# A change to a kernel

A Trainium2 kernel in raw Bass for eight cores. Each change is traced through the code before it is run; then its result is given, and at the end why.

## The inputs

From the reference program:

~~~python
D_MODEL = 1024
BATCH = 4
SEQ = 4096
DEPTH = 1
ATTN_HEADS = 4
ATTN_HEAD_DIM = 64
ATTN_WIDTH = ATTN_HEADS * 2 * ATTN_HEAD_DIM
CONV_WIDTH = D_MODEL // 2
CONV_K = 3
Q_BLOCK = 128
NORM_EPS = 1e-6
LAMBDA_PARAM_STD = 0.1
IN_SPLITS = (
    ATTN_WIDTH,
    ATTN_WIDTH,
    ATTN_WIDTH,
    ATTN_WIDTH,
    CONV_WIDTH,
    CONV_WIDTH,
    CONV_WIDTH,
    CONV_WIDTH,
    D_MODEL,
    D_MODEL,
)
IN_COLS = sum(IN_SPLITS)
kernel_name = "hybrid_diffattn_shortconv_gated_merge"
def setup_inputs(seed: int = 0) -> dict:
    key = jax.random.key(seed)
    ks = jax.random.split(key, 16)
    f32 = jnp.float32
    nrm = lambda k, shape, s: jax.random.normal(k, shape, f32) * s
    return {
        "x": nrm(ks[0], (BATCH, SEQ, D_MODEL), 1.0),
        "w_in": nrm(ks[1], (DEPTH, D_MODEL, IN_COLS), D_MODEL ** -0.5),
        "lambda_q1": nrm(ks[2], (DEPTH, ATTN_HEAD_DIM), LAMBDA_PARAM_STD),
        "lambda_k1": nrm(ks[3], (DEPTH, ATTN_HEAD_DIM), LAMBDA_PARAM_STD),
        "lambda_q2": nrm(ks[4], (DEPTH, ATTN_HEAD_DIM), LAMBDA_PARAM_STD),
        "lambda_k2": nrm(ks[5], (DEPTH, ATTN_HEAD_DIM), LAMBDA_PARAM_STD),
        "subln_gain": 1.0 + nrm(ks[6], (DEPTH, 2 * ATTN_HEAD_DIM), 0.02),
        "conv_w": nrm(ks[7], (DEPTH, CONV_K, CONV_WIDTH), CONV_K ** -0.5),
        "w_attn_o": nrm(ks[8], (DEPTH, ATTN_WIDTH, D_MODEL), ATTN_WIDTH ** -0.5),
        "w_conv_o": nrm(ks[9], (DEPTH, CONV_WIDTH, D_MODEL), CONV_WIDTH ** -0.5),
        "b_merge": nrm(ks[10], (DEPTH, 2 * D_MODEL), 0.01),
        "w_out": nrm(ks[11], (DEPTH, D_MODEL, D_MODEL), D_MODEL ** -0.5),
        "g_pre": 1.0 + nrm(ks[12], (DEPTH, D_MODEL), 0.02),
        "g_post": 1.0 + nrm(ks[13], (DEPTH, D_MODEL), 0.02),
    }
~~~

## The kernel

This version passes the check below. Parts that the changes do not touch are left out, as marked.

~~~python
import contextlib
import math
import ml_dtypes
import numpy as np
import concourse.bass as bass
import concourse.mybir as mybir
from concourse.bass_utils import run_bass_kernel_spmd
F32 = mybir.dt.float32
BF16 = mybir.dt.bfloat16
AF = mybir.ActivationFunctionType
ALU = mybir.AluOpType
D = 1024
KC = 8
NT = 4096
NOWN = 2048
NB = 16
EPS = 1e-6
LAM_INIT = 0.8 - 0.6 * math.exp(-0.3 * 0)
SLOPES = [2.0 ** (-8.0 * (i + 1) / 4) for i in range(4)]
# ... lines 20 to 30 stand in the diff
BACKLOG = 3.5
AHEAD_MAX = 0.5
CONV_LAG = 1
TAP_RANK = 5
JOIN_LEAD = 0.35
KQ_QUOTA = 1.0
BLOCKS = []
for t_ in range(4):
# ... lines 39 to 44 stand in the diff
    def diag(dl, place=None):
        return [(4 * s + dl, [(qb, qb if place is None else place) for qb in range(dl, 4)], True)]
# ... lines 47 to 53 left out
GROUPS = [(s, h) for one, two in ((3, 0), (2, 1)) for h in range(4) for s in (one, two)]
S_ORDER = [3, 0, 2, 1]
UNITS = []
for g_, (s_, h_) in enumerate(GROUPS):
# ... lines 58 to 60 left out
NG = len(GROUPS)
# ... lines 62 to 65 left out
    return sum(len(cols) for _, cols, _ in UNITS[n][3])
def exp_calls(p):
    n, kds = PIECES[p]
    _, s, h, segs, _, _ = UNITS[n]
    at = {}
    for j, cols, _ in segs:
        for qb, cb in cols:
            at[cb] = float(SLOPES[h] * 256.0 * (j - (4 * s + qb if h == 0 else 4 * s + 1.5)))
    runs = []
    for cb in sorted(at):
# ... lines 76 to 83 left out
    _, s, h, segs, first, _ = UNITS[n]
    order = []
    for j, cols, dg in segs:
        for k, (qb, cb) in enumerate(cols):
# ... lines 88 to 95 left out
    waiting, more, steps, quota = [], [], [[] for _ in range(NBLK)], 0.0
    for n in range(NBLK):
        kd, i = BLOCKS[n]
# ... lines 99 to 118 left out
KQ_EARLY = [x for step in KQ_STEPS for x in step]
KQ_LATE = late_tiles(KQ_EARLY)
# ... lines 121 to 129 stand in the diff
    lag = {"pe": 0.22, "act": 0.13, "dve": 0.13, "pool": 0.15}
    end = {}
# ... lines 132 to 134 left out
        end[item] = clock[eng] + lag[eng]
# ... lines 136 to 143 left out
    conv = []
    for q in range(16 + CONV_LAG):
        if q < 16:
            conv += ([("halo", q // 4)] if q % 4 == 0 else []) + [("cc", q // 4, q % 4), ("cx", q // 4, q % 4)]
# ... lines 148 to 159 stand in the diff
    vec = []
# ... lines 161 to 170 left out
    def av_of_group(g):
# ... lines 172 to 177 stand in the diff
        if kq:
            w = KQ_RING.get((kq[0][1], kq[0][4]))
# ... lines 180 to 193 left out
    while True:
# ... lines 195 to 198 left out
        now = clock[eng]
# ... lines 200 to 361 left out
        if eng == "dve":
            for item in vec:
                kind = item[0]
                rank = 5
                cost = 0.7
# ... lines 367 to 373 stand in the diff
                        need += [("gate", x[1] - NZ, 3)]
                    if x[0] == "zc" and 4 * x[1] + x[2] >= 2:
# ... lines 376 to 442 left out
            kind = item[0]
            if kind == "out":
                x = sides[item[1]]
# ... lines 446 to 451 stand in the diff
                elif x[0] == "cx":
# ... lines 453 to 464 left out
            elif kind == "copy_v":
                vec += [("lsum", item[1])] + [("comb", item[1], qb) for qb in range(4)]
# ... lines 467 to 474 stand in the diff
            continue
        for item in pool_q:
# ... lines 477 to 492 left out
        item, cost = ready[0][1:]
# ... lines 494 to 502 left out
        self.engine = engine
        self.seen = {}
    def wait_ge(self, sem, value):
        if self.seen.get(id(sem), 0) < value:
            self.seen[id(sem)] = value
            self.engine.wait_ge(sem, value)
def build_program():
    nc = bass.Bass("TRN2", target_bir_lowering=False)
# ... lines 511 to 517 stand in the diff
    lamv = din("lamv", [1, 256])
# ... lines 519 to 525 stand in the diff
    fsc_d = din("fsc", [128, 8])
    fone_d = din("fone", [128, 16], BF16)
# ... lines 528 to 530 left out
    side_at = {x: i for i, x in enumerate(SIDES)}
# ... lines 532 to 535 left out
    for item in order["pe"]:
        if item[0] in ("av", "avm"):
# ... lines 538 to 548 left out
    with contextlib.ExitStack() as st:
        K = 1024
        ARENA_BYTES = 212736
        arena = st.enter_context(nc.sbuf_tensor("arena", [128, ARENA_BYTES // 2], BF16))
        psum = st.enter_context(nc.psum_tensor("psum", [128, 8, 512], F32))
        def reg(off, nbytes, dt):
            assert off + nbytes <= ARENA_BYTES, (off, nbytes)
            a = arena[:, off // 2:(off + nbytes) // 2]
            return a.bitcast(F32) if dt == F32 else a
        def bank(b):
            return psum[:, b, :]
        def bank_bf16(b):
            return psum[:, b, :].bitcast(BF16)
        o = 0
        def take(n):
            nonlocal o
            r = o
            o += (n + 63) // 64 * 64
            return r
        identb = reg(take(256), 256, BF16)
        mask = reg(take(1024), 1024, BF16).rearrange("p (a q) -> p a q", a=4)
        fsc = reg(take(64), 32, F32)
        fone = reg(take(64), 32, BF16)
        gainb = reg(take(512), 512, F32)
        lamt = reg(take(1024), 1024, F32)
        small = reg(take(512), 512, F32)
        cw = reg(take(48), 48, F32)
        bm = reg(take(64), 64, F32)
# ... lines 577 to 589 stand in the diff
        V = reg(v_off, 33280, BF16).rearrange("p (j h e) -> p j h e", j=32, h=4)
        kt_off = take(32 * K)
        KT = [reg(kt_off + h * 8 * K, 8 * K, BF16) for h in range(4)]
        qt_off = take(16 * K)
        QT = [reg(qt_off + h * 4 * K, 4 * K, BF16) for h in range(4)]
        gattnT = reg(qt_off, 16 * K, BF16).rearrange("p (h t) -> p h t", h=4)
        pt_off = take(12 * K)
        oraw_off = take(2 * 2 * K)
        oraw = [reg(oraw_off + i * 2 * K, 2 * K, F32).rearrange("p (q e) -> p q e", q=4) for i in range(2)]
        gat_off = take(2 * K)
        gat = [reg(gat_off + i * K, K, BF16).rearrange("p (q e) -> p q e", q=4) for i in range(2)]
        att_t = reg(take(1024), 1024, F32)
        spare_off = take(4 * K)
# ... lines 603 to 618 stand in the diff
        wz_off = take(8 * K)
# ... lines 620 to 638 left out
        S_EPSD = small[:, 0:1]
# ... lines 640 to 647 left out
        S_LL = [small[:, 48 + 8 * i:56 + 8 * i] for i in range(2)]
# ... lines 649 to 666 stand in the diff
        d_wq = [sem(f"wq_landed{h}") for h in range(4)]
        d_const = sem("consts_landed")
# ... lines 669 to 671 left out
        d_wo = sem("wo_landed")
# ... lines 673 to 688 stand in the diff
        s_kq = sem("keys_stored")
        s_ones = sem("ones_columns_set")
# ... lines 691 to 701 left out
        s_comb = sem("maps_combined")
# ... lines 703 to 709 stand in the diff
        s_tanh = sem("side_tanh")
# ... lines 711 to 730 left out
        H = 16 * NBLK
# ... lines 732 to 746 stand in the diff
            if what == "k":
                c0 = (kd * 4 + t) * 512
# ... lines 749 to 758 left out
        def partner_keys_used(t):
            return max(k for k, x in enumerate(KQ_EARLY) if x[0] == "k" and x[1:3] == (1, t)) + 1
# ... lines 761 to 791 stand in the diff
            engine.dma_start(out=lamt, in_=lamv.partition_broadcast(128)).then_inc(d_const, 16)
# ... lines 793 to 808 stand in the diff
                if n < NB:
                    if n >= NOS:
                        sp.wait_ge(s_oadd, n - NOS + 1)
                    engine.dma_start(out=xres[n % NOS], in_=x_perm[OUT[n] * 128:(OUT[n] + 1) * 128, :]).then_inc(d_xres[n % NOS], 16)
# ... lines 813 to 823 left out
            for b in range(NOS):
                sp.wait_ge(d_out[b], 16 * len(range(b, NB - 1, NOS)))
            sp.wait_ge(d_last[0], 16)
# ... lines 827 to 866 stand in the diff
                else:
# ... lines 868 to 885 stand in the diff
                    for b in range(8 * t + 4 * kd, 8 * t + 4 * kd + 4):
# ... lines 887 to 933 left out
            def side_step(i, k):
# ... lines 935 to 946 left out
                elif x[0] == "z":
                    s, h = GROUPS[x[1]]
                    pe.wait_ge(d_wz, 16)
                    qb = k // 2
                    for kc in range(4 * (k % 2), 4 * (k % 2) + 4):
# ... lines 952 to 957 stand in the diff
                    for kc in range(KC):
                        mm = engine.matmul(bank(bk)[:, 32 * k:32 * k + 32], lhsT=ring[w % NR][:, kc, :], rhs=hTh[:, kc, :],
# ... lines 960 to 983 left out
            for m in range(NM):
# ... lines 985 to 1007 left out
                for br, half in ((0, gattnT), (1, gconvT)):
                    if m >= 2:
                        pe.wait_ge(s_mprod, 2 * (m - 2) + br + 1)
# ... lines 1011 to 1018 stand in the diff
# ... lines 1019 to 1026 left out
            for n in range(NB):
# ... lines 1028 to 1035 left out
                for half in range(2):
                    for j in range(KC):
                        mm = engine.matmul(bank(b0 + half), lhsT=yT[:, j, i * 128:(i + 1) * 128], rhs=wo[:, j, half * 512:(half + 1) * 512],
                                           start=(j == 0), stop=(j == KC - 1))
# ... lines 1040 to 1064 stand in the diff
                    engine.activation(out=S_E2, in_=S_S2, func=AF.Exp).then_inc(s_lamexp, 1)
                for what, kd, t, h in KQ_STEPS[n]:
                    act.wait_ge(s_kqmm, tile + 1)
                    engine.copy(out=kq_dst(what, kd, t, h), in_=bank(4 + tile % 4)).then_inc(s_kq, 1)
# ... lines 1069 to 1129 left out
            i = OUT[n]
# ... lines 1131 to 1191 stand in the diff
                    engine.tensor_scalar(out=cw, in0=cw, scalar1=0.5, scalar2=None, op0=ALU.mult).then_inc(s_scaled, 1)
                    engine.tensor_scalar(out=bm, in0=bm, scalar1=0.5, scalar2=None, op0=ALU.mult).then_inc(s_scaled, 1)
                    ve.wait_ge(s_lamexp, 2)
                    engine.tensor_tensor(out=S_NLAM, in0=S_E2, in1=S_E1, op=ALU.subtract).then_inc(s_lam, 1)
# ... lines 1196 to 1210 left out
            def take_side(i):
                x = SIDES[i]
                bk = SIDE_BANK[i]
# ... lines 1214 to 1219 stand in the diff
                    if g >= NZ:
                        ve.wait_ge(s_gate, 4 * (g - NZ) + 4)
                    engine.scalar_tensor_tensor(out=sz[g % NZ].rearrange("p b n -> p (b n)"), in0=tt[tanh_slot(x)], scalar=1.0, in1=bank(bk),
                                                op0=ALU.add, op1=ALU.mult).then_inc(s_out, 1)
# ... lines 1224 to 1268 left out
                engine.scalar_tensor_tensor(out=gconvT[:, c, S_ORDER[t] * 512:(S_ORDER[t] + 1) * 512], in0=tt[tanh_slot(("zc", c, t))], scalar=1.0, in1=zr[t % 2],
                                            op0=ALU.add, op1=ALU.mult).then_inc(s_cgate, 1)
# ... lines 1271 to 1301 left out
            def head_mean(g):
# ... lines 1303 to 1306 left out
                engine.tensor_scalar(out=S_MS[ob], in0=S_MS[ob], scalar1=1.0 / 128, scalar2=EPS, op0=ALU.mult, op1=ALU.add).then_inc(s_ms, 1)
            def head_gate(g, qb):
                ob = g % 2
# ... lines 1310 to 1316 stand in the diff
                ve.wait_ge(s_out, side_at["z", g] + 1)
                gv = gainb.unsqueeze(1).broadcast_to([128, 4, 128])
                engine.tensor_tensor(out=sz[g % NZ], in0=sz[g % NZ], in1=gv, op=ALU.mult).then_inc(s_zgain, 1)
# ... lines 1320 to 1382 left out
            for half in range(2):
                cols = slice(half * 512, half * 512 + 512)
                engine.scalar_tensor_tensor(out=ostage[b][:, cols], in0=ostage[b][:, cols], scalar=rsf[:, n:n + 1], in1=xres[b][:, cols],
                                            op0=ALU.mult, op1=ALU.add).then_inc(s_tail, 1)
        def gpsimd_program(engine):
# ... lines 1388 to 1407 stand in the diff
                src = w_y[src[1]] if isinstance(src, tuple) else w_chunk[src]
                engine.dma_start(out=ring[w % NR], in_=src.rearrange("p (a b) -> p a b", a=KC)).then_inc(d_ring[w % NR], 16)
# ... lines 1410 to 1434 left out
                        last_tile = [i for i, x in enumerate(SIDES) if x[0] == "kq" and KQ_RING.get((x[1], x[4])) == w - NR][-1]
# ... lines 1436 to 1484 left out
def kernel(x, w_in, lambda_q1, lambda_k1, lambda_q2, lambda_k2, subln_gain, conv_w,
# ... lines 1486 to 1497 left out
    lamv = np.concatenate([f32(lambda_q1)[0], f32(lambda_k1)[0], f32(lambda_q2)[0], f32(lambda_k2)[0]]).reshape(1, 256)
# ... lines 1499 to 1505 stand in the diff
    shared = dict(w_chunk=w_chunk, w_wide=w_wide, w_y=w_y, wo_r=wo_r, lamv=lamv, gsub=gsub, cw=cw, bm=bm, gpre=gpre, gpost=gpost,
                  identb=identb)
    per_r = []
# ... lines 1509 to 1512 left out
        mask = bf(np.concatenate([tri, tri, other, other], axis=1))
# ... lines 1514 to 1519 left out
        per_r.append((mask, f.reshape(128, 8), np.ascontiguousarray(np.stack([hi, lo], axis=3).reshape(128, 16))))
    in_maps = []
    for c in range(8):
        b, r = c // 2, c % 2
        xb = x[b].reshape(32, 128, D)
        x_perm = np.ascontiguousarray(np.concatenate([xb[r::2], xb[1 - r::2]], axis=0).reshape(NT, D))
        x_halo = np.zeros((NB, 2, D), dtype=np.float32)
        for i in range(NB):
# ... lines 1528 to 1534 stand in the diff
    out = np.empty_like(x)
# ... lines 1536 to 1539 left out
~~~

## The check

Each version is built for the chip and then run in the instruction-level simulator with its race detector on. The run must end, and the outputs must be finite and agree with the reference within bounds. A version can fail by a data race, a semaphore race, a deadlock, NaN or inf, wrong values, a read of memory that it has not written, or a refusal by the build. The simulator fills memory that was never written with NaN and refuses most reads of bytes that still belong to an earlier tile. The race detector takes semaphore waits and drains, with what follows from them, as order. Queue order serves between TensorE's matmuls and transposes, except in the row-tile case below; on another engine it does not order a compute instruction's write after an earlier compute instruction's read, whatever the distance. It also counts as data races, when nothing orders them, two engines on one PSUM bank and 32-partition quadrant, reads included; two matmuls from different row tiles of one tiling mode into one bank and quadrant; and two Pool instructions in which different Q7 cores both read or both write the same 16 partitions, the cores being counted from each operand's start partition. A wait on an engine's compute instruction covers its earlier compute instructions. Most reads of SBUF or PSUM bytes last written under another tensor's name are refused, padding included.

## Change 1, to the kernel above

~~~diff
--- before.py
+++ after.py
@@ -20,11 +20,10 @@
 NPT = 4
 NZ = 2
 NR = 6
-NX, NXN = 6, 4
+NX = 10
 NOS = 4
-TURN_FIRST = 4
-LEAD = 4
-DMA_FROM = 10
+FIRST = 4
+VECTOR_SUMS = 2
 PIECE_KDS = ((0,), (1,))
 Z_AHEAD = 0
 PACE = 0.05
@@ -39,6 +38,9 @@
     BLOCKS += [(0, 4 * t_ + d_) for d_ in range(4)] + [(1, 4 * t_ + d_) for d_ in range(4)]
 BLOCKS.append((2, 0))
 NBLK = len(BLOCKS)
+STAT = [[0], [1], [2], [3]] + [[n, n + 1] for n in range(4, NBLK - 1, 2)] + [[NBLK - 1]]
+STAT_OF = {n: k for k, blocks in enumerate(STAT) for n in blocks}
+NSTAT = len(STAT)
 def group_units(s):
     def full(j):
         return [(j, [(qb, qb) for qb in range(4)], False)]
@@ -121,9 +123,9 @@
 KQ_RING = {("k", 2): 0, ("q", 2): 1, ("k", 3): 2, ("q", 3): 3}
 CONV_W = 4
 MERGE_W = 20
-SIDE_STEPS = {"kq": 8, "z": 8, "halo": 2, "cc": 8, "cx": 8, "cb": 8, "zc": 8}
-SIDE_MM = {"kq": 0.2155, "z": 0.228, "halo": 0.22, "cc": 0.2155, "cx": 0.2155, "cb": 0.2155, "zc": 0.2155}
-NSIDE = len(KQ_LATE) + NG + 4 + 4 * 16
+SIDE_STEPS = {"kq": 8, "z": 8, "tr": 1, "halo": 2, "cc": 8, "cx": 8, "cb": 8, "zc": 8}
+SIDE_MM = {"kq": 0.2155, "z": 0.228, "tr": 0.24, "halo": 0.22, "cc": 0.2155, "cx": 0.2155, "cb": 0.2155, "zc": 0.2155}
+NSIDE = len(KQ_LATE) + NG + NG - 1 + 4 + 4 * 16
 def deal():
     order = {"pe": [], "act": [], "dve": [], "pool": []}
     clock = {"pe": 0.0, "act": 0.0, "dve": 0.0, "pool": 0.0}
@@ -148,12 +150,12 @@
         if q >= CONV_LAG:
             conv += [("cb", (q - CONV_LAG) // 4, (q - CONV_LAG) % 4), ("zc", (q - CONV_LAG) // 4, (q - CONV_LAG) % 4)]
     kq = [("kq", *x) for x in KQ_LATE]
-    nx = {"qk": 0, "av": 0, "exp": 0, "z": 0, "mask": 0, "comb": 0, "w": 0, "conv": 0}
+    nx = {"qk": 0, "av": 0, "exp": 0, "z": 0, "tr": 0, "mask": 0, "comb": 0, "w": 0, "conv": 0}
     avm = []
     cur = None
     bank_free = {7: 0.0}
     banks = []
-    total_side = sum(SIDE_STEPS[x[0]] * SIDE_MM[x[0]] for x in kq + conv) + NG * 1.83
+    total_side = sum(SIDE_STEPS[x[0]] * SIDE_MM[x[0]] for x in kq + conv) + NG * 2.07
     total_att = sum(ncols(n) for n in range(NU))
     side_time = 0.0
     att_done = 0
@@ -172,6 +174,9 @@
         return av_of_unit([n for n in range(NU) if UNITS[n][0] == g][-1])
     def side_pick(now):
         g = UNITS[min(PIECES[min(nx["qk"], len(PIECES) - 1)][0], NU - 1)][0]
+        g_ = nx["tr"]
+        if g_ < NG - 1 and ("gate", g_, 3) in end and end["gate", g_, 3] <= now:
+            return ("tr", g_)
         z = nx["z"]
         if z < NG and (z <= g + Z_AHEAD) and (z < NZ or ("gate", z - NZ, 3) in end) and now >= end["wz"]:
             return ("z", z)
@@ -367,7 +372,7 @@
                 if kind == "out":
                     x = sides[item[1]]
                     need = [("full", item[1])]
-                    cost = {"halo": 0.42}.get(x[0], 0.69)
+                    cost = {"halo": 0.42, "tr": 0.36}.get(x[0], 0.69)
                     if x[0] in ("z", "zc"):
                         need.append(("tanh", item[1]))
                     if x[0] == "z" and x[1] >= NZ:
@@ -446,6 +451,8 @@
                 bank_free[banks[item[1]]] = end[item]
                 if x[0] == "kq":
                     end[("sideout", *x)] = end[item]
+                elif x[0] == "tr":
+                    end["turned", x[1]] = end[item]
                 elif x[0] == "z":
                     end["z_in", x[1]] = end[item]
                     vec.append(("zgain", x[1]))
@@ -467,8 +474,6 @@
                 vec += [("sq", item[1], qb) for qb in range(4)] + [("ms", item[1])]
             elif kind == "comb":
                 nx["comb"] += 1
-            elif kind == "gate" and item[2] == 3:
-                end["turned", item[1]] = end[item] + 4.5
             elif kind == "ms":
                 pool_q.append(("rs", item[1]))
                 vec += [("gate", item[1], qb) for qb in range(4)]
@@ -511,7 +516,8 @@
     def din(name, shape, dt=F32):
         return nc.dram_tensor(name, list(shape), dt, kind="ExternalInput").ap()
     x_perm = din("x_perm", [NT, D])
-    x_halo = din("x_halo", [32, D])
+    x_turn = din("x_turn", [32, 128, KC * 128])
+    x_halo = din("x_halo", [128, KC * 32])
     w_chunk = din("w_chunk", [48, 128, KC * 128])
     w_wide = din("w_wide", [2, 128, KC * 512])
     wo_r = din("wo_r", [128, 8 * D])
@@ -519,7 +525,7 @@
     gsub = din("gsub", [1, 128])
     cw_d = din("cw", [128, 12])
     bm_d = din("bm", [128, 16])
-    gpre_d = din("gpre", [1, D])
+    gpre_d = din("gpre", [128, KC])
     gpost_d = din("gpost", [1, D])
     identb_d = din("identb", [128, 128], BF16)
     mask_d = din("mask", [128, 512], BF16)
@@ -577,13 +583,14 @@
         stats = reg(take(1024), 1024, F32)
         hpair = reg(take(128), 128, F32).rearrange("p (b n) -> p b n", b=NB)
         hcc = reg(take(128), 128, F32)
+        gcol = reg(take(64), 32, F32)
+        onesb = reg(take(256), 256, BF16)
         g_off = take(4 * K)
-        gpre = reg(g_off, 4 * K, F32)
         gpost = reg(g_off, 4 * K, F32)
         raw = reg(g_off, 4160, F32).rearrange("p (m q e) -> p m q e", m=2, q=4)
-        assert g_off + 4160 <= 9 * K
-        assert o <= 9 * K, o
-        o = 9 * K
+        assert g_off + 4160 <= 9 * K + 512
+        assert o <= 9 * K + 512, o
+        o = 9 * K + 512
         hTo = reg(take(32 * K), 32 * K, BF16).rearrange("p (a b) -> p a b", a=KC)
         hTh = reg(take(512), 512, BF16).rearrange("p (a b) -> p a b", a=KC)
         v_off = take(33280)
@@ -603,16 +610,19 @@
         PT = [reg(a, 4 * K, BF16).rearrange("p (a q) -> p a q", a=4) for a in (pt_off, pt_off + 4 * K, pt_off + 8 * K, spare_off)[:NPT]]
         late_ring = [take(2 * K), take(2 * K)]
         r0 = o
-        x_off = [take(4 * K) for _ in range(4)] + [spare_off, pt_off + 8 * K]
-        xring = [reg(a, 4 * K, F32) for a in x_off]
-        xn_off = [take(2 * K) for _ in range(2)] + [pt_off, pt_off + 2 * K]
-        xn = [reg(a, 2 * K, BF16) for a in xn_off]
-        junk = reg(pt_off + 4 * K, 2 * K, BF16)
+        take(20 * K)
         hTp = [reg(take(8 * K), 8 * K, BF16).rearrange("p (a b) -> p a b", a=KC) for _ in range(2)]
         wk = [reg(take(2 * K), 2 * K, BF16).rearrange("p (a b) -> p a b", a=KC) for _ in range(4)]
-        wq = [reg(take(2 * K), 2 * K, BF16).rearrange("p (a b) -> p a b", a=KC) for _ in range(4)]
-        wv = [reg(a, 2 * K, BF16).rearrange("p (a b) -> p a b", a=2) for a in late_ring + [oraw_off, gat_off]]
-        grow = reg(kt_off, 4 * K, F32)
+        wq = [reg(take(2 * K), 2 * K, BF16).rearrange("p (a b) -> p a b", a=KC) for _ in range(2)]
+        wv = [reg(take(2 * K), 2 * K, BF16).rearrange("p (a b) -> p a b", a=2) for _ in range(4)]
+        xr = reg(pt_off, 40 * K, F32).rearrange("p (n a b) -> p n a b", n=NX, a=KC)
+        assert pt_off + 40 * K <= r0 + 13 * K
+        squares = [reg(qt_off + (2 + i) * 4 * K, 4 * K, F32) for i in range(2)]
+        sums = [reg(r0 + (13 + i) * K, K, F32) for i in range(2)]
+        roots = [reg(r0 + (15 + i) * K, K, F32) for i in range(2)]
+        rms = [reg(r0 + (17 + i) * K, K, F32) for i in range(2)]
+        sum_hi, sum_lo = [reg(take(512), 512, BF16) for _ in range(2)]
+        lam_t = reg(r0 + 19 * K + 512, 512, F32)
         assert o <= ARENA_BYTES, o
         o = r0
         ring = [reg(a, 2 * K, BF16).rearrange("p (a b) -> p a b", a=KC) for a in [take(2 * K) for _ in range(4)] + late_ring]
@@ -649,18 +659,13 @@
         S_SS = [small[:, 64 + 4 * i:68 + 4 * i] for i in range(2)]
         S_MS = [small[:, 72 + 4 * i:76 + 4 * i] for i in range(2)]
         S_RS = [small[:, 80 + 4 * i:84 + 4 * i] for i in range(2)]
-        ss0 = stats[:, 0:40]
-        sd0 = stats[:, 40:80]
-        rs0 = stats[:, 80:120]
         ssf = stats[:, 120:152]
         sdf = stats[:, 152:168]
         rsf = stats[:, 168:184]
         def sem(name):
             return st.enter_context(nc.semaphore("s_" + name))
         d_x = [sem(f"x_landed{b}") for b in range(NX)]
-        d_turn = [sem(f"block_turned{b}") for b in range(NXN)]
-        d_ident = sem("ident_landed")
-        d_grow = sem("grow_landed")
+        d_gcol = sem("gain_landed")
         d_fsc = sem("fsc_landed")
         d_wv = [sem(f"wv_landed{q}") for q in range(4)]
         d_wk = [sem(f"wk_landed{h}") for h in range(4)]
@@ -673,16 +678,18 @@
         d_xres = [sem(f"xres_landed{b}") for b in range(NOS)]
         d_out = [sem(f"out_stored{b}") for b in range(NOS)]
         d_last = [sem(f"last_stored{b}") for b in range(2)]
-        s_onerow = sem("one_row_set")
         s_eps = sem("eps_set")
-        s_grow = sem("gain_row_spread")
-        s_gpre = sem("gpre_copied")
+        s_onesb = sem("ones_set")
         s_square = sem("block_squared")
-        s_root = sem("block_root")
-        s_recip = sem("block_reciprocal")
-        s_normed = sem("block_normed")
-        s_turned = sem("block_transposed")
-        s_ht = sem("block_stored")
+        s_level = sem("square_sums_halved")
+        s_sum = sem("square_sums")
+        s_vsum = sem("square_sums_by_vector")
+        s_hi = sem("sums_rounded")
+        s_lo = sem("sums_rest")
+        s_sqmm = sem("sums_spread")
+        s_root = sem("sums_root")
+        s_recip = sem("sums_reciprocal")
+        s_normed = sem("columns_normed")
         s_vmm = sem("values_summed")
         s_v = sem("values_stored")
         s_kqmm = sem("keys_summed")
@@ -703,7 +710,6 @@
         s_sq = sem("heads_squared")
         s_ms = sem("head_mean_squares")
         s_rs = sem("head_norms")
-        d_gturn = [sem("gate_turned_%d" % i) for i in range(2)]
         s_gate = sem("heads_gated")
         s_full = sem("side_tile_full")
         s_out = sem("side_tile_taken")
@@ -732,15 +738,16 @@
         n_tanh = len(tanh_tiles)
         def x_source(n):
             kd, i = BLOCKS[n]
-            return x_halo if kd == 2 else x_perm[(kd * 16 + i) * 128:(kd * 16 + i + 1) * 128, :]
-        def by_dma(n):
-            return DMA_FROM <= n < NBLK - 1
-        def stored(n):
-            return sum(1 for k in range(n + 1) if not by_dma(k))
-        def turned(n):
-            return 16 * sum(1 for k in range(n + 1) if by_dma(k) and k % NXN == n % NXN)
-        def rows_of(n):
+            return x_halo if kd == 2 else x_turn[kd * 16 + i]
+        def tokens_of(n):
             return 32 if BLOCKS[n][0] == 2 else 128
+        def normed(n):
+            return KC * (STAT_OF[n] + 1)
+        def wait_sums(queue, n):
+            if n < VECTOR_SUMS:
+                queue.wait_ge(s_vsum, n + 1)
+            else:
+                queue.wait_ge(s_sum, n - VECTOR_SUMS + 1)
         def x_landed(n):
             return 16 * (n // NX + 1)
         def kq_dst(what, kd, t, h):
@@ -761,31 +768,19 @@
         def sync_program(engine):
             sp = Once(engine)
             def x_load(n):
-                if n >= NBLK:
-                    return
                 if n >= NX:
-                    sp.wait_ge(s_normed, n - NX + 1)
-                engine.dma_start(out=xring[n % NX][0:rows_of(n), :], in_=x_source(n)).then_inc(d_x[n % NX], 16)
-            def turn_block(n):
-                if not by_dma(n):
-                    return
-                kd, i = BLOCKS[n]
-                sp.wait_ge(s_normed, n + 1)
-                if kd == 1 and i >= 8:
-                    sp.wait_ge(s_kqmm, partner_keys_used(i // 4 - 2))
-                    sp.wait_ge(s_vmm, 8 * (i // 4 - 2) + 8)
-                dst = hTo[:, :, i * 128:(i + 1) * 128] if kd == 0 else hTp[(i // 4) % 2][:, :, (i % 4) * 128:(i % 4 + 1) * 128]
-                engine.dma_start_transpose(out=dst, in_=xn[n % NXN]).then_inc(d_turn[n % NXN], 16)
+                    sp.wait_ge(s_normed, normed(n - NX))
+                w = KC * tokens_of(n)
+                engine.dma_start(out=xr[:, n % NX, :, :].rearrange("p a b -> p (a b)")[:, 0:w], in_=x_source(n)).then_inc(d_x[n % NX], 16)
             x_load(0)
-            engine.dma_start(out=identb, in_=identb_d).then_inc(d_ident, 16)
-            engine.dma_start(out=grow[0:1, :], in_=gpre_d).then_inc(d_grow, 16)
+            engine.dma_start(out=gcol, in_=gpre_d).then_inc(d_gcol, 16)
             engine.dma_start(out=fsc, in_=fsc_d).then_inc(d_fsc, 16)
             x_load(1)
+            x_load(2)
             sp.wait_ge(d_wv[0], 16)
-            x_load(2)
+            x_load(3)
             sp.wait_ge(d_wv[2], 16)
-            x_load(3)
-            for n in range(4, 13):
+            for n in range(4, NX):
                 x_load(n)
             engine.dma_start(out=fone, in_=fone_d).then_inc(d_const, 16)
             engine.dma_start(out=mask, in_=mask_d.rearrange("p (a q) -> p a q", a=4)).then_inc(d_const, 16)
@@ -793,16 +788,9 @@
             engine.dma_start(out=cw, in_=cw_d).then_inc(d_const, 16)
             engine.dma_start(out=bm, in_=bm_d).then_inc(d_const, 16)
             engine.dma_start(out=gainb, in_=gsub.partition_broadcast(128)).then_inc(d_const, 16)
-            for n in range(13, NBLK):
-                turn_block(n - NX)
+            engine.dma_start(out=identb, in_=identb_d).then_inc(d_const, 16)
+            for n in range(NX, NBLK):
                 x_load(n)
-            for n in range(NBLK - NX, NBLK):
-                turn_block(n)
-            for g in range(NG - 1):
-                s, h = GROUPS[g]
-                sp.wait_ge(s_gate, 4 * g + 4)
-                engine.dma_start_transpose(out=gattnT[:, h, s * 512:(s + 1) * 512].rearrange("p (a q) -> p a q", a=4),
-                                           in_=gat[g % 2].rearrange("p q e -> p (q e)")).then_inc(d_gturn[g % 2], 16)
             sp.wait_ge(s_comb, 4 * NG)
             engine.dma_start(out=gpost, in_=gpost_d.partition_broadcast(128)).then_inc(d_gpost, 16)
             def residual(n):
@@ -827,40 +815,32 @@
             sp.wait_ge(d_last[1], 16)
         def tensor_program(engine):
             pe = Once(engine)
-            pe.wait_ge(s_onerow, 1)
-            pe.wait_ge(d_grow, 16)
-            for half in range(2):
-                engine.matmul(bank(6 + half), lhsT=att_t[0:1, 0:128], rhs=grow[0:1, half * 512:(half + 1) * 512],
-                              start=True, stop=True).then_inc(s_grow, 1)
+            def sums_spread(k):
+                if k >= NSTAT:
+                    return
+                w = sum(tokens_of(n) for n in STAT[k])
+                pe.wait_ge(s_onesb, 1)
+                pe.wait_ge(s_hi, k + 1)
+                pe.wait_ge(s_lo, k + 1)
+                if k >= 2:
+                    pe.wait_ge(s_root, k - 1)
+                engine.matmul(bank(k % 2)[:, 0:w], lhsT=onesb, rhs=sum_hi[:, 0:w], start=True, stop=False)
+                engine.matmul(bank(k % 2)[:, 0:w], lhsT=onesb, rhs=sum_lo[:, 0:w], start=False, stop=True).then_inc(s_sqmm, 1)
             def block_ready(n):
-                if by_dma(n):
-                    pe.wait_ge(d_turn[n % NXN], turned(n))
-                else:
-                    pe.wait_ge(s_ht, stored(n))
-            def transposes(n):
-                if n >= NBLK or by_dma(n):
-                    return
-                rows, nb, bk = rows_of(n), n % NXN, stored(n) % 2
-                pe.wait_ge(d_ident, 16)
-                pe.wait_ge(s_normed, n + 1)
-                if stored(n) > 2:
-                    pe.wait_ge(s_ht, stored(n) - 2)
-                for kc in range(KC):
-                    mm = engine.transpose(bank_bf16(bk)[:, kc * 128:kc * 128 + rows], xn[nb][0:rows, kc * 128:(kc + 1) * 128],
-                                          identb[0:rows, 0:rows])
-                mm.then_inc(s_turned, 1)
-            def values(n):
+                pe.wait_ge(s_normed, normed(n))
+            def value_bank(n):
+                return 2 + n if n < FIRST else 2 + n % 2
+            def values(n, steps=range(KC)):
                 kd, i = BLOCKS[n]
                 block_ready(n)
-                if n >= 2:
+                if n >= FIRST:
                     pe.wait_ge(s_v, n - 1)
-                for kc in range(KC):
-                    if n == 0 and kc == 6:
-                        transposes(1)
+                for kc in steps:
                     pe.wait_ge(d_wv[kc // 2], 16)
                     h = hTo[:, kc, i * 128:(i + 1) * 128] if kd == 0 else hTp[(i // 4) % 2][:, kc, (i % 4) * 128:(i % 4 + 1) * 128]
-                    mm = engine.matmul(bank(2 + n % 2), lhsT=h, rhs=wv[kc // 2][:, kc % 2, :], start=(kc == 0), stop=(kc == KC - 1))
-                mm.then_inc(s_vmm, 1)
+                    mm = engine.matmul(bank(value_bank(n)), lhsT=h, rhs=wv[kc // 2][:, kc % 2, :], start=(kc == 0), stop=(kc == KC - 1))
+                if kc == KC - 1:
+                    mm.then_inc(s_vmm, 1)
             def kq_step(what, kd, t, h, bk, kc):
                 if (what, h) in KQ_RING and (what, kd, t, h) in KQ_LATE:
                     w = ring[KQ_RING[what, h]]
@@ -868,18 +848,27 @@
                     w = wk[h] if what == "k" else wq[h]
                 rhs = hTo[:, kc, t * 512:(t + 1) * 512] if kd == 0 else hTp[t % 2][:, kc, :]
                 return engine.matmul(bank(bk), lhsT=w[:, kc, :], rhs=rhs, start=(kc == 0), stop=(kc == KC - 1))
-            transposes(0)
+            sums_spread(0)
+            sums_spread(1)
+            values(0, range(0, 4))
+            sums_spread(2)
+            values(1, range(0, 4))
+            values(0, range(4, 6))
+            values(1, range(4, 6))
+            values(2, range(0, 6))
+            for n in range(3):
+                values(n, range(6, KC))
+            sums_spread(3)
             tile = 0
             for n in range(NBLK):
-                if n >= TURN_FIRST:
-                    transposes(n + 1)
-                if BLOCKS[n][0] != 2:
+                k = STAT_OF[n]
+                if k >= 2 and n == STAT[k][0]:
+                    sums_spread(k + 2)
+                if 3 <= n < NBLK - 1:
                     values(n)
-                if 0 < n < TURN_FIRST:
-                    transposes(n + 1)
                 for what, kd, t, h in KQ_STEPS[n]:
-                    if tile == 0:
-                        pe.wait_ge(s_gpre, 2)
+                    if tile < 4:
+                        pe.wait_ge(s_v, FIRST)
                     if tile >= 4:
                         pe.wait_ge(s_kq, tile - 3)
                     pe.wait_ge((d_wk if what == "k" else d_wq)[h], 16)
@@ -952,6 +941,12 @@
                         i0 = (4 * s + qb) * 128
                         mm = engine.matmul(bank(bk)[:, qb * 128:(qb + 1) * 128], lhsT=hTo[:, kc, i0:i0 + 128], rhs=wz[:, kc, h * 128:(h + 1) * 128],
                                            start=(qb == 0 and kc == 0), stop=(kc == KC - 1), skip_group_check=True)
+                elif x[0] == "tr":
+                    g = x[1]
+                    pe.wait_ge(d_const, 112)
+                    pe.wait_ge(s_gate, 4 * g + 4)
+                    for qb in range(4):
+                        mm = engine.transpose(bank_bf16(bk)[:, qb * 128:(qb + 1) * 128], gat[g % 2][:, qb, :], identb)
                 elif x[0] == "halo":
                     w = CONV_W + 4 * x[1] + k
                     pe.wait_ge(d_ring[w % NR], ring_landed(w))
@@ -1011,8 +1006,7 @@
                     if m < 4:
                         if br == 0:
                             last = max(g for g in range(NG - 1) if GROUPS[g][0] == t)
-                            for b in range(2):
-                                pe.wait_ge(d_gturn[b], 16 * len(range(b, last + 1, 2)))
+                            pe.wait_ge(s_out, side_at["tr", last] + 1)
                             if m == LAST_TURN:
                                 pe.wait_ge(s_lasttaken, 1)
                         else:
@@ -1040,25 +1034,52 @@
                     mm.then_inc(s_omm, 1)
         def scalar_program(engine):
             act = Once(engine)
-            def statistics(n):
+            def square(n):
                 if n >= NBLK:
                     return
-                rows, b = rows_of(n), n % NX
-                act.wait_ge(d_x[b], x_landed(n))
-                engine.activation(out=junk[0:rows, :], in_=xring[b][0:rows, :], func=AF.Square,
-                                  accum_out=ss0[0:rows, n:n + 1]).then_inc(s_square, 1)
-                act.wait_ge(s_square, n + 1)
+                w = KC * tokens_of(n)
+                act.wait_ge(d_x[n % NX], x_landed(n))
+                if n >= 2:
+                    wait_sums(act, n - 2)
+                engine.activation(out=squares[n % 2][:, 0:w], in_=xr[:, n % NX, :, :].rearrange("p a b -> p (a b)")[:, 0:w],
+                                  func=AF.Square).then_inc(s_square, 1)
+            def round_sums(k):
+                if k >= NSTAT:
+                    return
+                w = sum(tokens_of(n) for n in STAT[k])
+                wait_sums(act, STAT[k][-1])
+                if k:
+                    act.wait_ge(s_sqmm, k)
+                engine.copy(out=sum_hi[:, 0:w], in_=sums[k % 2][:, 0:w]).then_inc(s_hi, 1)
+            def root(k):
+                if k >= NSTAT:
+                    return
+                w = sum(tokens_of(n) for n in STAT[k])
                 act.wait_ge(s_eps, 1)
-                engine.activation(out=sd0[0:rows, n:n + 1], in_=ss0[0:rows, n:n + 1], func=AF.Sqrt, bias=S_EPSD[0:rows, :],
-                                  scale=1.0 / D).then_inc(s_root, 1)
-            for n in range(3):
-                statistics(n)
+                act.wait_ge(s_sqmm, k + 1)
+                if k >= 2:
+                    act.wait_ge(s_recip, k - 1)
+                engine.activation(out=roots[k % 2][:, 0:w], in_=bank(k % 2)[:, 0:w], func=AF.Sqrt, bias=S_EPSD, scale=1.0 / D).then_inc(s_root, 1)
+            def squares_of(k):
+                for n in STAT[k] if k < NSTAT else ():
+                    square(n)
+            squares_of(0)
+            round_sums(0)
+            squares_of(1)
+            root(0)
+            round_sums(1)
+            for k in range(1, 4):
+                squares_of(k + 1)
+                root(k)
+                round_sums(k + 1)
+            squares_of(5)
             tile = 0
             for n in range(NBLK):
-                if n <= LEAD:
-                    statistics(n + 3)
-                if n >= LEAD:
-                    statistics(n + 4)
+                k = STAT_OF[n]
+                if k >= 2 and n == STAT[k][0]:
+                    squares_of(k + 4)
+                    round_sums(k + 3)
+                    root(k + 2)
                 if n == NBLK - 4:
                     act.wait_ge(s_lamsum, 2)
                     engine.activation(out=S_E1, in_=S_S1, func=AF.Exp).then_inc(s_lamexp, 1)
@@ -1131,61 +1152,76 @@
             engine.dma_start(out=out_own[i * 128:(i + 1) * 128, 512:1024], in_=ostage[n % NOS][:, 512:1024]).then_inc(d_last[1], 16)
         def vector_program(engine):
             ve = Once(engine)
-            engine.memset(att_t[0:1, 0:128], 1.0).then_inc(s_onerow, 1)
-            for half in range(2):
-                ve.wait_ge(s_grow, half + 1)
-                engine.tensor_copy(out=gpre[:, half * 512:(half + 1) * 512], in_=bank(6 + half)).then_inc(s_gpre, 1)
-            def norm(n):
-                if n >= NBLK:
+            def sum_squares(n):
+                ve.wait_ge(s_square, n + 1)
+                engine.tensor_reduce(out=sums[STAT_OF[n] % 2][:, 0:128], in_=squares[n % 2].rearrange("p (a b) -> p b a", a=KC),
+                                     axis=mybir.AxisListType.X, op=ALU.add).then_inc(s_vsum, 1)
+            def rest_of_sums(k):
+                if k >= NSTAT:
                     return
-                rows, b, nb = rows_of(n), n % NX, n % NXN
-                ve.wait_ge(s_root, n + 1)
-                engine.reciprocal(out=rs0[0:rows, n:n + 1], in_=sd0[0:rows, n:n + 1]).then_inc(s_recip, 1)
-                ve.wait_ge(s_recip, n + 1)
-                ve.wait_ge(s_gpre, 2)
-                if n >= NXN and by_dma(n - NXN):
-                    ve.wait_ge(d_turn[nb], turned(n - NXN))
-                elif n >= NXN:
-                    ve.wait_ge(s_turned, stored(n - NXN))
-                engine.scalar_tensor_tensor(out=xn[nb][0:rows, :], in0=xring[b][0:rows, :], scalar=rs0[0:rows, n:n + 1],
-                                            in1=gpre[0:rows, :], op0=ALU.mult, op1=ALU.mult).then_inc(s_normed, 1)
-            def store_block(n):
-                if n >= NBLK or by_dma(n):
+                w = sum(tokens_of(n) for n in STAT[k])
+                ve.wait_ge(s_hi, k + 1)
+                if k:
+                    ve.wait_ge(s_sqmm, k)
+                engine.tensor_tensor(out=sum_lo[:, 0:w], in0=sums[k % 2][:, 0:w], in1=sum_hi[:, 0:w], op=ALU.subtract).then_inc(s_lo, 1)
+            def norm(k):
+                if k >= NSTAT:
                     return
-                kd, i = BLOCKS[n]
-                if kd == 0:
-                    dst = hTo[:, :, i * 128:(i + 1) * 128]
-                elif kd == 1:
-                    dst = hTp[(i // 4) % 2][:, :, (i % 4) * 128:(i % 4 + 1) * 128]
-                    if i >= 8:
-                        ve.wait_ge(s_kqmm, partner_keys_used(i // 4 - 2))
-                        ve.wait_ge(s_vmm, 8 * (i // 4 - 2) + 8)
-                else:
-                    dst = hTh
-                ve.wait_ge(s_turned, stored(n))
-                engine.tensor_copy(out=dst, in_=bank_bf16(stored(n) % 2).rearrange("p (a b) -> p a b", a=KC)[:, :, 0:rows_of(n)]).then_inc(s_ht, 1)
+                w = sum(tokens_of(n) for n in STAT[k])
+                nt, n0 = tokens_of(STAT[k][0]), STAT[k][0]
+                kd, i = BLOCKS[n0]
+                ve.wait_ge(s_root, k + 1)
+                engine.reciprocal(out=rms[k % 2][:, 0:w], in_=roots[k % 2][:, 0:w]).then_inc(s_recip, 1)
+                ve.wait_ge(s_recip, k + 1)
+                ve.wait_ge(d_gcol, 16)
+                if kd == 1 and i >= 8:
+                    ve.wait_ge(s_kqmm, partner_keys_used(i // 4 - 2))
+                    ve.wait_ge(s_vmm, 8 * (i // 4 - 2) + 8)
+                for kc in range(KC):
+                    if kd == 0:
+                        dst = hTo[:, kc, i * 128:i * 128 + w]
+                    elif kd == 1:
+                        dst = hTp[(i // 4) % 2][:, kc, (i % 4) * 128:(i % 4) * 128 + w]
+                    else:
+                        dst = hTh[:, kc, :]
+                    if kd == 2:
+                        src = xr[:, n0 % NX, :, :].rearrange("p a b -> p (a b)")[:, kc * 32:kc * 32 + 32]
+                    else:
+                        src = xr[:, n0 % NX:n0 % NX + len(STAT[k]), kc, :]
+                        dst = dst.rearrange("p (a b) -> p a b", b=128)
+                    in1 = rms[k % 2][:, 0:w] if kd == 2 else rms[k % 2][:, 0:w].rearrange("p (a b) -> p a b", b=128)
+                    engine.scalar_tensor_tensor(out=dst, in0=src, scalar=gcol[:, kc:kc + 1], in1=in1, op0=ALU.mult,
+                                                op1=ALU.mult).then_inc(s_normed, 1)
             def store_values(n):
                 kd, i = BLOCKS[n]
                 ve.wait_ge(d_fsc, 16)
                 ve.wait_ge(s_vmm, n + 1)
                 fb = fsc[:, kd * 4:kd * 4 + 4].unsqueeze(2).broadcast_to([128, 4, 128])
-                engine.tensor_tensor(out=V[:, kd * 16 + i, :, 0:128], in0=bank(2 + n % 2).rearrange("p (h e) -> p h e", h=4), in1=fb,
+                engine.tensor_tensor(out=V[:, kd * 16 + i, :, 0:128], in0=bank(2 + n if n < FIRST else 2 + n % 2).rearrange("p (h e) -> p h e", h=4), in1=fb,
                                      op=ALU.mult).then_inc(s_v, 1)
+            sum_squares(0)
+            rest_of_sums(0)
+            sum_squares(1)
             norm(0)
-            store_block(0)
+            rest_of_sums(1)
             norm(1)
+            rest_of_sums(2)
+            norm(2)
+            rest_of_sums(3)
             for n in range(NBLK):
-                store_block(n + 1)
-                if n == LEAD:
-                    norm(n + 2)
+                k = STAT_OF[n]
+                if k >= 2 and n == STAT[k][0]:
+                    if k == 2:
+                        norm(3)
+                    rest_of_sums(k + 2)
+                    norm(k + 2)
                 if BLOCKS[n][0] != 2:
                     store_values(n)
-                norm(n + 2 if n < LEAD else n + 3)
                 if n == NBLK - 4:
-                    ve.wait_ge(d_const, 96)
-                    engine.scalar_tensor_tensor(out=att_t[:, 0:64], in0=lamt[:, 0:64], scalar=1.0, in1=lamt[:, 64:128],
+                    ve.wait_ge(d_const, 112)
+                    engine.scalar_tensor_tensor(out=lam_t[:, 0:64], in0=lamt[:, 0:64], scalar=1.0, in1=lamt[:, 64:128],
                                                 op0=ALU.mult, op1=ALU.mult, accum_out=S_S1).then_inc(s_lamsum, 1)
-                    engine.scalar_tensor_tensor(out=att_t[:, 64:128], in0=lamt[:, 128:192], scalar=1.0, in1=lamt[:, 192:256],
+                    engine.scalar_tensor_tensor(out=lam_t[:, 64:128], in0=lamt[:, 128:192], scalar=1.0, in1=lamt[:, 192:256],
                                                 op0=ALU.mult, op1=ALU.mult, accum_out=S_S2).then_inc(s_lamsum, 1)
                     engine.tensor_scalar(out=gainb, in0=gainb, scalar1=float(0.5 * (1.0 - LAM_INIT)), scalar2=None,
                                          op0=ALU.mult).then_inc(s_scaled, 1)
@@ -1214,6 +1250,9 @@
                 ve.wait_ge(s_full, i + 1)
                 if x[0] == "kq":
                     engine.tensor_copy(out=kq_dst(*x[1:]), in_=bank(bk)).then_inc(s_out, 1)
+                elif x[0] == "tr":
+                    s, h = GROUPS[x[1]]
+                    engine.tensor_copy(out=gattnT[:, h, s * 512:(s + 1) * 512], in_=bank_bf16(bk)[:, 0:512]).then_inc(s_out, 1)
                 elif x[0] == "z":
                     g = x[1]
                     ve.wait_ge(s_tanh, tanh_rank[i])
@@ -1310,7 +1349,7 @@
                 ve.wait_ge(s_rs, 2 * g + 2)
                 ve.wait_ge(s_zgain, g + 1)
                 if g >= 2:
-                    ve.wait_ge(d_gturn[ob], 16 * (g // 2))
+                    ve.wait_ge(s_out, side_at["tr", g - 2] + 1)
                 engine.scalar_tensor_tensor(out=gat[ob][:, qb, :], in0=oraw[ob][:, qb, :], scalar=S_RS[ob][:, qb:qb + 1],
                                             in1=sz[g % NZ][:, qb, :], op0=ALU.mult, op1=ALU.mult).then_inc(s_gate, 1)
             def z_gain(g):
@@ -1388,20 +1427,40 @@
             po = Once(engine)
             engine.memset(S_EPSD, EPS).then_inc(s_eps, 1)
             engine.memset(S_NEGH, -0.5).then_inc(s_eps, 1)
+            engine.memset(onesb, 1.0).then_inc(s_onesb, 1)
             for q in range(4):
                 engine.dma_start(out=wv[q], in_=w_wide[0][:, q * 1024:(q + 1) * 1024].rearrange("p (a b) -> p a b", a=2)).then_inc(d_wv[q], 16)
-            for h in range(4):
-                po.wait_ge(d_x[2 + h], 16)
+            def halve_squares(n):
+                w = tokens_of(n)
+                sq = squares[n % 2]
+                k = STAT_OF[n]
+                c0 = 128 * (n - STAT[k][0])
+                n0 = n - VECTOR_SUMS
+                po.wait_ge(s_square, n + 1)
+                engine.tensor_tensor(out=sq[:, 0:4 * w], in0=sq[:, 0:4 * w], in1=sq[:, 4 * w:8 * w], op=ALU.add).then_inc(s_level, 1)
+                po.wait_ge(s_level, 2 * n0 + 1)
+                engine.tensor_tensor(out=sq[:, 0:2 * w], in0=sq[:, 0:2 * w], in1=sq[:, 2 * w:4 * w], op=ALU.add).then_inc(s_level, 1)
+                po.wait_ge(s_level, 2 * n0 + 2)
+                if k >= 2:
+                    po.wait_ge(s_lo, k - 1)
+                engine.tensor_tensor(out=sums[k % 2][:, c0:c0 + w], in0=sq[:, 0:w], in1=sq[:, w:2 * w], op=ALU.add).then_inc(s_sum, 1)
+            def key_weight(h):
                 engine.dma_start(out=wk[h], in_=w_chunk[4 + h].rearrange("p (a b) -> p a b", a=KC)).then_inc(d_wk[h], 16)
-            for h in range(2):
-                po.wait_ge(d_x[2 * h], 32)
+            def query_weight(h):
                 engine.dma_start(out=wq[h], in_=w_chunk[h].rearrange("p (a b) -> p a b", a=KC)).then_inc(d_wq[h], 16)
-            po.wait_ge(d_const, 96)
-            for kd in range(2):
-                engine.tensor_copy(out=V[:, kd * 16:kd * 16 + 16, :, 128:130],
-                                   in_=fone[:, kd * 8:kd * 8 + 8].rearrange("p (h e) -> p h e", h=4).unsqueeze(1).broadcast_to(
-                                       [128, 16, 4, 2])).then_inc(s_ones, 1)
-            po.wait_ge(s_normed, NBLK)
+            for n in range(VECTOR_SUMS, NBLK):
+                if 2 <= n < 6:
+                    key_weight(n - 2)
+                elif 6 <= n < 8:
+                    query_weight(n - 6)
+                halve_squares(n)
+                if n == 12:
+                    po.wait_ge(d_const, 112)
+                    for kd in range(2):
+                        engine.tensor_copy(out=V[:, kd * 16:kd * 16 + 16, :, 128:130],
+                                           in_=fone[:, kd * 8:kd * 8 + 8].rearrange("p (h e) -> p h e", h=4).unsqueeze(1).broadcast_to(
+                                               [128, 16, 4, 2])).then_inc(s_ones, 1)
+            po.wait_ge(s_normed, KC * NSTAT)
             engine.dma_start(out=wz, in_=w_wide[1].rearrange("p (a b) -> p a b", a=KC)).then_inc(d_wz, 16)
             def weight(w):
                 src = w_order[w]
@@ -1499,7 +1558,7 @@
     gsub = f32(subln_gain)[0].reshape(1, 128)
     cw = np.ascontiguousarray(f32(conv_w)[0].reshape(3, 4, 128).transpose(2, 1, 0).reshape(128, 12))
     bm = np.ascontiguousarray(f32(b_merge)[0].reshape(16, 128).T)
-    gpre = f32(g_pre)[0].reshape(1, D)
+    gpre = np.ascontiguousarray(f32(g_pre)[0].reshape(KC, 128).T)
     gpost = f32(g_post)[0].reshape(1, D)
     identb = bf(np.eye(128))
     kk = np.arange(128)
@@ -1528,7 +1587,9 @@
             first = 128 * (2 * i + r)
             if first >= 2:
                 x_halo[i] = x[b][first - 2:first]
-        in_maps.append(dict(x_perm=x_perm, x_halo=x_halo.reshape(32, D), mask=per_r[r][0], fsc=per_r[r][1], fone=per_r[r][2],
+        x_turn = np.ascontiguousarray(x_perm.reshape(32, 128, KC, 128).transpose(0, 3, 2, 1).reshape(32, 128, KC * 128))
+        x_halo = np.ascontiguousarray(x_halo.reshape(32, KC, 128).transpose(2, 1, 0).reshape(128, KC * 32))
+        in_maps.append(dict(x_perm=x_perm, x_turn=x_turn, x_halo=x_halo, mask=per_r[r][0], fsc=per_r[r][1], fone=per_r[r][2],
                             **shared))
     nc = _get_program()
     res = run_bass_kernel_spmd(nc, in_maps, core_ids=list(range(8)))
~~~

### Trace

1. The diff, in order.
- Constants: NX=10, FIRST=4, VECTOR_SUMS=2; STAT groups blocks.
- Scheduler: a "tr" side tile, NSIDE + NG-1, "turned" set at its out.
- Inputs: x_turn, x_halo and gpre laid out feature-major.
- Arena: gcol, onesb, base 9K+512, xr, squares, sums, roots, rms, sum_hi/lo, lam_t, wv moved, wq cut to 2.
- Semaphores: s_level, s_sum, s_vsum, s_hi, s_lo, s_sqmm replace the transpose ones; d_gturn goes.
- Sync: x_load into 10 slots, transposing DMAs removed, identb on d_const.
- PE: sums_spread in banks 0/1, values in banks 2 to 5, "tr" step.
- ACT: square, round_sums, root. DVE: sum_squares, rest_of_sums, norm, "tr" out. Pool: halve_squares, d_const 112.
- Host: the three layouts.

2. Space in bytes. The constants through hcc end at 4864; gcol 4928, onesb 5184, g_off+4160 = 9344 ≤ 9728. Then hTo 42496, hTh 43008, V 76288, KT 109056, QT 125440, PT 137728, oraw 141824, gat 143872, att_t 144896, spare 148992, late_ring 153088 = r0. Adding 20K gives 173568, hTp 189952, wk 198144, wq 202240, wv 210432, sum_hi/lo 211456 ≤ 212736. xr covers pt_off to pt_off+40K = r0+13K, exactly the assert's limit. The later-phase total rises by 512 and has left-out lines, so it cannot be formed.

3. Layout. x_turn is (block, feature, KC, token), so "p (n a b)" gives a=KC, b=token. Halo is [128, 8*32], read as kc*32:kc*32+32. gpre is [128, 8], gcol 8 floats. The sum over kc, then the ones matmul over partitions, yields the row's sum on every partition; hi plus lo keeps about 16 bits. Operands are legal: Pool touches SBUF only, the matmul is bf16, and DVE's scalar is [128,1].

4. STAT: four singles, pairs (4,5) to (30,31), [32]; NSTAT=19 and s_normed ends at 152. A pair's slots start at an even n0%10, at most 8:10, so they never wrap. Pairs do not cross an own/partner border, since runs are four long.

5. Does the start deadlock? square(0), vsum 1, hi 1, lo 1, spread(0), root(0), norm(0) go forward. DVE issues sum 0, rest 0, sum 1, norm 0, rest 1. ACT's round_sums(2) needs s_sum 1, and Pool's halve(2) needs s_square 3 and s_lo 1: met. PE's spread(3) follows values(2), which needs norm(2) = 24; norm(2) needs root(2), from spread(2), issued earlier. The preamble leaves squares through stat 5, rounds 4, roots 3, spreads 3, norms 2. The loop at n=2 does squares 6, round 5, root 4, spread 4, norm 3 and 4. All counts join.

6. Middle trip, k=10, n=16. ACT's squares_of(14) reads blocks 24,25; x_load(24) needs normed(14), stat 9: done. round_sums(13) needs sqmm 13, spread(12), which needs lo 13 from DVE's rest(12), issued before norm(12). norm(12) writes i=8, hTp[0], and waits `partner_keys_used(0)` and s_vmm 8. With DVE held there, PE may run through step 17, as values(17) needs s_v 16. The quota loop is in left-out lines; at one tile per block, at most 6 own and 4 partner tiles would be done by about block 12. For t=3 the hold is at n=24, with PE able to reach 25, and 20 tiles from block 3 end near 22. The printed constants show no cycle.

7. Are reuse hazards open on the buffers? squares: square(n) waits the sum of n-2. sums: Pool waits s_lo k-1, and rest(k-2) itself waited s_hi. sum_hi: `act.wait_ge(s_sqmm, k)`, and PE had waited s_lo, covering DVE's read too. sum_lo: same wait in DVE. roots: s_recip k-1. Bank k%2: s_root k-1. rms is written by reciprocal(k) after same-engine reads by norm(k-2), where queue order does not serve; yet s_root k+1 follows s_sqmm, which follows s_lo k+1, and rest(k) stands after norm(k-1) on DVE. That wait covers those reads.

8. Pool levels: blocks 2.. give n0=0.., waits 2*n0+1 and +2 against two increments a block. Each core works on its own partitions, and both levels are waited on, as the Trainium skill's GPSIMD engine reference asks for when cores differ.

9. Value banks: n=0..3 use 2,3,4,5; n=4 waits s_v 3 for bank 2; n=6 waits s_v 5, the store of 4. Tiles under 4 wait s_v 4 before banks 4 to 7. Split values keep `start` at kc=0 in separate banks, so by the Trainium skill's PSUM page one start clears only its own bank.

10. d_x: the second increment on a slot comes after s_normed, which follows ACT's wait on the first. d_const: fone, mask, lamt, cw, bm, gainb, identb = 7*16 = 112, the new value at every printed wait.

11. Overlays. squares lie on QT[2] and QT[3]; only wq 0 and 1 are loaded early, so those QT tiles come from side tiles later. Could PT, oraw or gat be written before the norms through norm(18) have read the xr slots? PE's values(30) waits s_v 29, the store of block 28, which follows norm(18) on DVE; attention follows on PE. lam_t at r0+19.5K: wz lies at r0+8K to 16K and the ring under 8K plus late_ring, so Pool's early DMAs miss it. Those DMAs wait s_normed 152, after the last reads of sums, roots and rms. The late buffers over wv are left out.

12. "tr": four bf16 [128,128] transposes fill 512 of the bank's half-words, even and aligned, so each element lands at its address by the Trainium skill's PSUM page. DVE copies them to gattnT[:, h, s*512:...] in qb order. Gate g waits `side_at["tr", g - 2] + 1`, which follows s_full, so PE's read of gat is over. DVE could wait on its own later instruction if the scheduler put gate g first; "turned" is now set at the out, while its consumer and the advance of nx["tr"] are in left-out lines. The merge waits s_out for the last "tr" of each t.

13. Weighing. Every printed chain closes. The riskiest new access is the rewrite of rms and of xr-overlaid bytes, closed by `pe.wait_ge(s_lo, k + 1)` and by `pe.wait_ge(s_v, n - 1)` in values(30). What remains are left-out scheduler and late-layout lines. The forecast is a pass.

Verdict before the run: it passes the check (chance of passing: 77 in 100).

### Result

The version passed the check.

## Why change 1 passed

A near version deadlocked:

~~~text
DeadlockException: Deadlock detected!
simulate(): machine quiescent with 5 timeline(s) still parked — deadlock:
  Core 0: ACT waits for PL, PL waits for DVE, DVE waits for ACT.
  Core 0: ACT is stuck at I-193 (EventSemaphore, just before kernel.py:1038): s_square_sums (Sem148) is 4 and must be >= 5. PL I-9985 (TensorTensor, kernel.py:1432) would add 1, but comes 1 instruction after I-9984, where PL is stuck; 26 more instructions would add to it.
[cut]
~~~

From that version to this one (the hunks that bear on the fault; one other is left out):

~~~diff
--- before.py
+++ after.py
@@ -30,6 +30,4 @@
 BACKLOG = 3.5
 AHEAD_MAX = 0.5
-AHEAD = 6
-SQUARE_AHEAD = 8
 CONV_LAG = 1
 TAP_RANK = 5
@@ -41,5 +39,5 @@
 BLOCKS.append((2, 0))
 NBLK = len(BLOCKS)
-STAT = [[0], [1]] + [[n, n + 1] for n in range(2, NBLK - 1, 2)] + [[NBLK - 1]]
+STAT = [[0], [1], [2], [3]] + [[n, n + 1] for n in range(4, NBLK - 1, 2)] + [[NBLK - 1]]
 STAT_OF = {n: k for k, blocks in enumerate(STAT) for n in blocks}
 NSTAT = len(STAT)
@@ -1055,20 +1061,24 @@
                     act.wait_ge(s_recip, k - 1)
                 engine.activation(out=roots[k % 2][:, 0:w], in_=bank(k % 2)[:, 0:w], func=AF.Sqrt, bias=S_EPSD, scale=1.0 / D).then_inc(s_root, 1)
-            square(0)
+            def squares_of(k):
+                for n in STAT[k] if k < NSTAT else ():
+                    square(n)
+            squares_of(0)
             round_sums(0)
-            square(1)
+            squares_of(1)
             root(0)
             round_sums(1)
-            root(1)
-            squared, rounded, rooted = 2, 2, 2
+            for k in range(1, 4):
+                squares_of(k + 1)
+                root(k)
+                round_sums(k + 1)
+            squares_of(5)
             tile = 0
             for n in range(NBLK):
-                while squared < NBLK and squared <= n + SQUARE_AHEAD:
-                    square(squared)
-                    squared += 1
-                while rounded < NSTAT and STAT[rounded][0] <= n + AHEAD:
-                    round_sums(rounded)
-                    root(rounded)
-                    rounded += 1
+                k = STAT_OF[n]
+                if k >= 2 and n == STAT[k][0]:
+                    squares_of(k + 4)
+                    round_sums(k + 3)
+                    root(k + 2)
                 if n == NBLK - 4:
                     act.wait_ge(s_lamsum, 2)
@@ -1196,10 +1206,14 @@
             rest_of_sums(1)
             norm(1)
-            made = 2
+            rest_of_sums(2)
+            norm(2)
+            rest_of_sums(3)
             for n in range(NBLK):
-                while made < NSTAT and STAT[made][0] <= n + AHEAD:
-                    rest_of_sums(made)
-                    norm(made)
-                    made += 1
+                k = STAT_OF[n]
+                if k >= 2 and n == STAT[k][0]:
+                    if k == 2:
+                        norm(3)
+                    rest_of_sums(k + 2)
+                    norm(k + 2)
                 if BLOCKS[n][0] != 2:
                     store_values(n)
~~~

The easiest place to break is how far ACT squares ahead of its own rounding. `square(n)` waits for the sum of block n-2. Pool can write that sum only after `po.wait_ge(s_lo, k - 1)`, DVE's `rest_of_sums(k-2)` waits for `s_hi`, and ACT raises `s_hi` in `round_sums(k-2)`. All these waits are in the code.

The near version squared through block 8 (`SQUARE_AHEAD = 8`) at n=0 before `round_sums(2)`. There `square(8)` needs the sum of block 6, s_sum 5. With pairs from block 2, block 6 has k=4, so Pool needs s_lo 3, DVE needs s_hi 3, and that is the third rounding, queued behind `square(8)`. The message matches: s_square_sums is 4 and must be 5, ACT, PL and DVE in a ring. It does not name the Pool and DVE waits, so those two are likely.

Here `squares_of(k + 4)` needs at most the sums of group k+3. Pool then needs s_lo k+2, which is `rest_of_sums(k+1)` and `round_sums(k+1)`, both issued earlier. At n=2, `square(9)` needs s_sum 6; block 7 has k=5, s_lo 4, and `round_sums(3)` stands in the preamble. The last trips repeat this relation.

On a chip. No chip run of this version is shown, and a pass in the simulator leaves that open.

The trace in hindsight. The forecast was right. Step 5 decided it: it walked the preamble and the n=2 trip and listed which squares and rounds are issued. However, "All counts join" did not spell out the ring through `po.wait_ge(s_lo, k - 1)`, the one the near version closed on. Step 7 used that wait only for buffer reuse, and step 6's middle trip did not follow it.

Step 6's tile counts ("at most 6 own and 4 partner tiles", "end near 22") were a guess on left-out lines. Steps 2, 11 and 12 left the later space total, the buffers over wv, and the scheduler's "turned" consumer open. The asserts on ARENA_BYTES settle the space total at the build, and the pass settles the other two for the simulator only.

To carry over. When an engine runs ahead with a producer step and later makes the value that frees its double buffer, follow the buffer-free wait through every engine back to that queue. Check that the releasing instruction is issued before the step that needs it.
